# A change to a kernel

A Trainium2 kernel in Tile. Each change is traced through the code before it is run; then its result is given, and at the end why.

## The inputs

From the reference program:

~~~python
D_MODEL = 1024
BATCH = 1
SEQ = 256
DEPTH = 2
GRID_W = 64
CTX_LEN = 256
D_FF = 2816
N_MOD = 9
N_BRANCH = 3
FOURIER_GROUPS = 4
FOURIER_CH = 64
RET_HEADS = 6
RET_QK = 32
RET_V = 64
RET_CHUNK = 128
DIFF_HEADS = 6
DIFF_QK = 32
DIFF_V = 64
Q_BLOCK = 128
ROPE_BASE = 10000.0
EPS = 1e-6
F_W = FOURIER_GROUPS * FOURIER_CH
RET_QW = RET_HEADS * RET_QK
RET_VW = RET_HEADS * RET_V
DIFF_QW = DIFF_HEADS * 2 * DIFF_QK
DIFF_VW = DIFF_HEADS * DIFF_V
D_IN = F_W + 2 * RET_QW + 2 * RET_VW + 2 * DIFF_QW + DIFF_VW + N_BRANCH * D_MODEL
kernel_name = "hybrid_fourier_retention_diffattn_dit"
_drawn_inputs = setup_inputs
def setup_inputs(seed: int = 0) -> dict:
    key = jax.random.key(seed)
    ks = jax.random.split(key, 20)
    f32 = jnp.float32
    def nrm(k, shape, scale):
        return jax.random.normal(k, shape, f32) * scale
    base_logit = jnp.log(2.0 ** (5.0 + jnp.arange(RET_HEADS, dtype=f32)) - 1.0)
    return {
        "x": nrm(ks[0], (BATCH, SEQ, D_MODEL), 1.0),
        "c": nrm(ks[1], (BATCH, D_MODEL), 1.0),
        "ctx": nrm(ks[2], (BATCH, CTX_LEN, D_MODEL), 1.0),
        "c_ctx": nrm(ks[3], (D_MODEL,), 1.0),
        "w_ada": nrm(ks[4], (DEPTH, D_MODEL, N_MOD * D_MODEL), 0.5 * D_MODEL ** -0.5),
        "b_ada": nrm(ks[5], (DEPTH, N_MOD * D_MODEL), 0.02),
        "norm_g": 1.0 + nrm(ks[6], (DEPTH, 3, D_MODEL), 0.02),
        "ffn_w1": nrm(ks[7], (DEPTH, 2, D_MODEL, D_FF), D_MODEL ** -0.5),
        "ffn_w3": nrm(ks[8], (DEPTH, 2, D_MODEL, D_FF), D_MODEL ** -0.5),
        "ffn_w2": nrm(ks[9], (DEPTH, 2, D_FF, D_MODEL), D_FF ** -0.5),
        "w_in": nrm(ks[10], (DEPTH, D_MODEL, D_IN), D_MODEL ** -0.5),
        "ret_decay_logit": base_logit + nrm(ks[11], (DEPTH, 2, RET_HEADS), 0.01),
        "diff_lambda": nrm(ks[12], (DEPTH, 4, DIFF_QK), 0.1),
        "diff_subln": 1.0 + nrm(ks[13], (DEPTH, DIFF_V), 0.02),
        "w_branch_f": nrm(ks[14], (DEPTH, F_W, D_MODEL), F_W ** -0.5),
        "w_branch_r": nrm(ks[15], (DEPTH, RET_VW, D_MODEL), RET_VW ** -0.5),
        "w_branch_d": nrm(ks[16], (DEPTH, DIFF_VW, D_MODEL), DIFF_VW ** -0.5),
        "w_out": nrm(ks[17], (DEPTH, D_MODEL, D_MODEL), D_MODEL ** -0.5),
        "final_g": 1.0 + nrm(ks[18], (D_MODEL,), 0.02),
    }
def setup_inputs(seed=0):
    import zlib
    import numpy as np
    out = dict(_drawn_inputs(seed))
    spreads = {}
    factors = {'norm_g': 5.538, 'diff_subln': 26.972, 'final_g': 8.547}
    for name, (base, spread) in spreads.items():
        noise = np.random.default_rng([zlib.crc32(name.encode()), seed]).standard_normal(out[name].shape)
        drawn = base * np.exp(spread * noise) if base else spread * noise
        out[name] = jnp.asarray(drawn.astype(out[name].dtype))
    for name, factor in factors.items():
        out[name] = (out[name] * factor).astype(out[name].dtype)
    return out
~~~

## The kernel

This version passes the check below. Parts that the changes do not touch are left out, as marked.

~~~python
import math
from contextlib import ExitStack
from itertools import zip_longest
import numpy as np
import concourse.bass as bass
import concourse.tile as tile
from concourse import mybir
from concourse._compat import with_exitstack
F32 = mybir.dt.float32
F32R = mybir.dt.float32r
AF = mybir.ActivationFunctionType
ALU = mybir.AluOpType
AX = mybir.AxisListType
P = 128
D = 1024
KD = D // P
L = 256
NTOK = 2 * L
DEPTH = 2
DFF = 2816
KF = DFF // P
NMOD = 9
GRID_W = 64
HEADS = 6
QK = 32
DV = 64
EPS = 1e-6
SCALE = QK ** -0.5
O_F, O_RQ, O_RK, O_RV, O_RG, O_DQ, O_DK, O_DV, O_GT = 0, 256, 448, 640, 1024, 1408, 1792, 2176, 2560
def _constants():
# ... lines 31 to 33 left out
    def swap(half):
        m = np.zeros((P, P), f32)
        for p in range(P):
            m[p ^ half, p] = 1.0
        return m
    out["k_perm"] = np.stack([swap(16), swap(8)], 1)
    def inv(dim):
        return (10000.0 ** (-(np.arange(0, dim, 2, dtype=f32) / f32(dim)).astype(np.float64))).astype(f32)
    t = np.arange(L)
    p = np.arange(P)
# ... lines 44 to 64 left out
    out["k_dftl"] = np.ascontiguousarray(cl.reshape(2, P, 2, L).transpose(1, 0, 2, 3)).astype(f32)
    return out
@with_exitstack
def dit_kernel(ctx: ExitStack, tc: tile.TileContext, I: dict, out: bass.AP):
    nc = tc.nc
    v, s, te, gp, sy = nc.vector, nc.scalar, nc.tensor, nc.gpsimd, nc.sync
    const = ctx.enter_context(tc.tile_pool(name="const", bufs=1))
    xp = ctx.enter_context(tc.tile_pool(name="xp", bufs=1))
    hp = ctx.enter_context(tc.tile_pool(name="hp", bufs=1))
    wr = ctx.enter_context(tc.tile_pool(name="wr", bufs=4))
    wh = ctx.enter_context(tc.tile_pool(name="wh", bufs=4))
    sm = ctx.enter_context(tc.tile_pool(name="sm", bufs=2))
    ps = ctx.enter_context(tc.tile_pool(name="ps", bufs=2, space=bass.MemoryType.PSUM))
    def psum(name):
        return ps.tile([P, 2, 512], F32, tag="ps", name=name)
    def psum_bg(name):
        return ps.tile([P, 2, 512], F32, tag="psf", name=name)
    def cload(name, shape):
        t = const.tile(shape, F32, name=name)
        sy.dma_start(t, I[name])
        return t
    ident = cload("k_ident", [P, P])
    rows = sm.tile([72, P], F32, tag="brow", name="rows", bufs=1)
    sy.dma_start(rows[0:8], I["c"].rearrange("b (k p) -> (b k) p", p=P))
    sy.dma_start(rows[8:16], I["c_ctx"].rearrange("(k p) -> k p", p=P))
    sy.dma_start(rows[16:64], I["norm_g"].rearrange("l n (k p) -> (l n k) p", p=P))
    sy.dma_start(rows[64:72], I["final_g"].rearrange("(k p) -> k p", p=P))
    ones = const.tile([P, P], F32, name="ones")
    v.memset(ones, 1.0 / D)
    bones = const.tile([P, P], F32, name="bones")
    v.memset(bones, 0.0)
    for i in range(2):
        v.memset(bones[DV * i:DV * (i + 1), DV * i:DV * (i + 1)], 1.0 / DV)
    ones32 = const.tile([P, 32], F32, name="ones32")
    v.memset(ones32, 1.0)
    eps = const.tile([P, 1], F32, name="eps")
    v.memset(eps, EPS)
    X = [xp.tile([P, KD, NTOK], F32, tag="x", name="xT")]
    dram = ctx.enter_context(tc.tile_pool(name="dram", bufs=1, space=bass.MemoryType.DRAM))
    colT = const.tile([P, 72], F32, name="colT")
    pt = psum("pt_rows")
    te.transpose(pt[:, 0, 0:72], rows[0:72, :], ident[0:72, 0:72])
    v.tensor_copy(colT, pt[:, 0, 0:72])
    cs = const.tile([P, KD, 2], F32, name="cs")
    s.activation(cs, colT[:, 0:16].rearrange("p (t k) -> p k t", t=2), AF.Silu)
    ng = colT[:, 16:64].rearrange("p (l n k) -> p l n k", l=2, n=3)
    fg = colT[:, 64:72]
    modT, biasT = [], []
    for l in range(DEPTH):
        modT.append(const.tile([P, NMOD, KD, 2], F32, name=f"modT{l}"))
        biasT.append(const.tile([P, NMOD * KD], F32, name=f"biasT{l}"))
    amod = [const.tile([P, 3, KD, 2], F32, name=f"amod{l}") for l in range(DEPTH)]
    gmod = [const.tile([P, 2, KD, 2], F32, name=f"gmod{l}") for l in range(DEPTH)]
    def load_bias(l):
        br = sm.tile([72, P], F32, tag="brow", name=f"brow{l}", bufs=1)
        sy.dma_start(br, I["b_ada"][l].rearrange("(k p) -> k p", p=P))
        pb = psum_bg(f"pb{l}")
        te.transpose(pb[:, 0, 0:72], br, ident[0:72, 0:72])
        v.tensor_copy(biasT[l], pb[:, 0, 0:72])
    def modulated(l, m):
        if m % 3 == 1:
            n = m // 3
            v.scalar_tensor_tensor(amod[l][:, n], modT[l][:, m], 1.0, ng[:, l, n].unsqueeze(2).to_broadcast([P, KD, 2]),
                                   op0=ALU.add, op1=ALU.mult)
        if m in (2, 8):
            v.tensor_scalar_mul(gmod[l][:, m // 8], modT[l][:, m], 0.5)
    def ada_first(l, hf, pool, c32):
        pa = psum_bg(f"pa{l}")
        for k in range(KD):
            w = wr.tile([P, 2, 512], F32, tag="wr", name="wada")
            sy.dma_start(w, I["w_ada"][l, k * P:(k + 1) * P, 0:2 * D]
                         .rearrange("p (m h c) -> p m h c", m=2, h=2)[:, :, hf])
            for m in range(2):
                te.matmul(pa[32 * m:32 * m + 32, 0, :], c32[:, k, :], w[:, m], start=(k == 0), stop=(k == KD - 1),
                          tile_position=(0, 32 * m))
            yield
        mrow = pool.tile([64, 512], F32, tag="mrow", name="mrow")
        v.tensor_copy(mrow, pa[0:64, 0, :])
# ... lines 143 to 149 left out
        v.scalar_tensor_tensor(amod[l][:, 0, k4], modT[l][:, 1, k4], 1.0,
                               ng[:, l, 0, k4].unsqueeze(2).to_broadcast([P, 4, 2]), op0=ALU.add, op1=ALU.mult)
        yield
    def ada(l, m, pool):
        acc = pool.tile([P, 2, D], F32, tag="aacc", name="aacc")
        for k in range(KD):
            w = wr.tile([P, D], F32, tag="wr", name="wada")
            sy.dma_start(w, I["w_ada"][l, k * P:(k + 1) * P, m * D:(m + 1) * D])
            for t in range(2):
                if k == 0:
                    v.tensor_scalar_mul(acc[:, t], w, cs[:, k, t:t + 1])
                else:
                    v.scalar_tensor_tensor(acc[:, t], w, cs[:, k, t:t + 1], acc[:, t], op0=ALU.mult, op1=ALU.add)
            yield
        pa = psum_bg(f"pa{l}_{m}")
        for q in range(4):
            te.matmul(pa[32 * q:32 * q + 32, 0, :], ones32, acc[:, q % 2, (q // 2) * 512:(q // 2 + 1) * 512],
                      start=True, stop=True, tile_position=(0, 32 * q))
        mrow = pool.tile([P, 512], F32, tag="mrow", name="mrow")
# ... lines 169 to 175 left out
        modulated(l, m)
        yield
    pending = []
    def background(n):
        while n > 0 and pending:
            try:
                next(pending[0])
                n -= 1
            except StopIteration:
                pending.pop(0)
    def weave(main, fill, share):
        due = 0.0
        live = True
        for _ in main:
            due += share
            while live and due >= 1:
                due -= 1
                live = next(fill, "end") != "end"
        for _ in fill:
            pass
    def split(srcs, nk, n, own=None):
        pool, tag = own or (wh, "w")
        raw = wr.tile([P, nk, n], F32, tag="wr", name="wraw")
        o = 0
        for src in srcs:
            wd = src.shape[-1]
            sy.dma_start(raw[:, :, o:o + wd], src)
            o += wd
        if tag == "v":
            hi, lo = (pool.tile([P, 3, NTOK], F32R, tag=f"v{i}", name=x).rearrange("p a b -> p (a b)")[:, 0:nk * n]
                      .rearrange("p (k n) -> p k n", k=nk) for i, x in enumerate(("whi", "wlo")))
        else:
            hi = pool.tile([P, nk, n], F32R, tag=tag + "hi", name="whi")
            lo = pool.tile([P, nk, n], F32R, tag=tag + "lo", name="wlo")
        split_act(hi, lo, raw)
        return hi, lo
    def rowsof(w, k0, nk, c0, n):
        return w[k0 * P:(k0 + nk) * P, c0:c0 + n].rearrange("(k p) n -> p k n", p=P)
    def mm3(o, wt, k, c0, x, start, stop):
        hi, lo = wt
        xh, xl = x
        a, b = hi[:, k, c0:c0 + P], lo[:, k, c0:c0 + P]
        te.matmul(o, a, xh, start=start, stop=False)
        te.matmul(o, a, xl, start=False, stop=False)
        te.matmul(o, b, xh, start=False, stop=stop)
    def split_act(hi, lo, src):
        s.copy(hi, src)
        v.tensor_tensor(lo, src, hi.bitcast(F32), ALU.subtract)
    def rsqrt(y, t, ms):
        s.activation(y, ms, AF.Abs_reciprocal_sqrt, bias=eps)
        v.tensor_tensor(t, y, y, ALU.mult)
        v.scalar_tensor_tensor(t, ms, EPS, t, op0=ALU.add, op1=ALU.mult)
        v.tensor_scalar(t, t, -0.5, 1.5, op0=ALU.mult, op1=ALU.add)
        v.tensor_tensor(y, y, t, ALU.mult)
    class Stats:
        def __init__(self, name):
            self.name, self.n = name, [0, 0]
            self.acc = sm.tile([P, NTOK], F32, tag="acc", name=f"acc_{name}", bufs=1)
            self.rstd = sm.tile([P, NTOK], F32, tag="rstd", name=f"rstd_{name}", bufs=1)
        def add(self, k, t):
# ... lines 236 to 238 left out
            else:
                sq = sm.tile([P, L], F32, tag="sq", name="sq")
# ... lines 241 to 243 left out
            if self.n[t] == KD:
                ms = psum(f"ms_{self.name}{t}")[:, 0, 0:L]
                te.matmul(ms, ones, self.acc[:, c], start=True, stop=True)
                tmp = sm.tile([P, L], F32, tag="sq", name="rtmp")
                rsqrt(self.rstd[:, c], tmp, ms)
    def norm_mod(st, l, n, nt, hhi, hlo, ks=range(KD)):
        for t in range(nt // L):
            c = slice(t * L, (t + 1) * L)
            for k in ks:
                h = sm.tile([P, L], F32, tag="h", name="h")
                v.tensor_tensor(h, X[0][:, k, c], st.rstd[:, c], ALU.mult)
                s.activation(h, h, AF.Identity, scale=amod[l][:, n, k, t:t + 1], bias=modT[l][:, 3 * n, k, t:t + 1])
                split_act(hhi[:, k, c], hlo[:, k, c], h)
    def residual(gate, d, t, acc):
        c = slice(t * L, (t + 1) * L)
        v.scalar_tensor_tensor(X[0][:, d, c], acc[:, c], gate[:, d, t:t + 1], X[0][:, d, c],
                               op0=ALU.mult, op1=ALU.add)
    def product(acc, chunks, x, nt, apart=False, outer=False, tiles=2):
        xh, xl = x
        last = chunks[-1][1] + chunks[-1][2] - 1
        for c in ([slice(t * L, (t + 1) * L) for t in range(nt // L)] if apart else [slice(0, nt)]):
            for ms in ([(m,) for m in range(tiles)] if outer else [range(tiles)]):
                for wt, k0, n in chunks:
                    for k in range(n):
                        for m in ms:
                            mm3(acc[:, m, c], wt, k, m * P, (xh[:, k0 + k, c], xl[:, k0 + k, c]),
                                k0 + k == 0, k0 + k == last)
            yield
    def run(gen):
        for _ in gen:
            pass
    def new_h(name):
        return (hp.tile([P, KD, NTOK], F32R, tag="hhi", name=f"hhi_{name}"),
                hp.tile([P, KD, NTOK], F32R, tag="hlo", name=f"hlo_{name}"))
    def load(w, kt, c0, r0=0, pool=None, tags=()):
        return [(split([rowsof(w, r0 + k, min(4, kt - k), c0, 2 * P)], min(4, kt - k), 2 * P,
                       pool and (pool, tags[k // 4])), k, min(4, kt - k))
                for k in range(0, kt, 4)]
    def to_residual(w, kt, x, nt, gate, st, pool, tags, r0=0):
        for cg in range(4):
            acc = psum("py")
            last = st is not None and cg == 3
            if last:
                chunks = load(w, kt, cg * 2 * P, r0, pool, tags)
                for t, _ in enumerate(product(acc, chunks, x, nt, apart=True, outer=True)):
                    for d in range(2):
                        residual(gate, 2 * cg + d, t, acc[:, d])
                        st.add(2 * cg + d, t)
            else:
                for k in range(0, kt, 4):
                    n = min(4, kt - k)
                    wt = split([rowsof(w, r0 + k, n, cg * 2 * P, 2 * P)], n, 2 * P)
                    for i in range(n):
                        for m in range(2):
                            mm3(acc[:, m, 0:nt], wt, i, m * P, (x[0][:, k + i, 0:nt], x[1][:, k + i, 0:nt]),
                                k + i == 0, k + i == kt - 1)
                    yield
                for t in range(nt // L):
                    for d in range(2):
                        residual(gate, 2 * cg + d, t, acc[:, d])
                        if st is not None:
                            st.add(2 * cg + d, t)
    def ffn(l, f, nt, st, mods, rest=None):
# ... lines 307 to 312 left out
        with tc.tile_pool(name=f"ffn{l}{f}", bufs=1) as fp:
            steps = (ada(*m, fp) for m in mods)
            pending[:] = [x for x in steps]
            total = len(mods) * (KD + 1)
            state = [0, 0]
            def tick():
                state[0] += 1
                want = min(total, -(-total * state[0] // 56))
                background(want - state[1])
                state[1] = max(want, state[1])
            for half, (g0, g1) in enumerate(((0, 6), (6, 11))):
                nk = 2 * (g1 - g0)
                ghi = fp.tile([P, 12, NTOK], F32R, tag="ghi", name="ghi")
                glo = fp.tile([P, 12, NTOK], F32R, tag="glo", name="glo")
                for g in range(g0, g1):
                    p1, p3 = psum("p1"), psum_bg("p3")
                    if g == 0 and rest is not None:
                        for k0 in (0, 4):
                            wts = [split([rowsof(w, k0, 4, 0, 2 * P)], 4, 2 * P) for w in (w1, w3)]
                            for _ in zip(rest, range(KD if k0 == 0 else 1)):
                                pass
                            norm_mod(st, l, 2 * f, nt, hhi, hlo, range(k0, k0 + 4))
# ... lines 335 to 340 left out
                    elif g == 0:
                        for _ in zip_longest(*[product(acc, c, (hhi, hlo), nt, apart=True) for acc, c in zip((p1, p3), first)]):
                            pass
                    else:
                        for acc, w in ((p1, w1), (p3, w3)):
                            run(product(acc, load(w, KD, g * 2 * P), (hhi, hlo), nt))
                            tick()
                            tick()
                    j = slice(2 * (g - g0), 2 * (g - g0) + 2)
                    gt = fp.tile([P, 2, NTOK], F32, tag="gt", name="gt")[:, :, 0:nt]
                    s.activation(gt, p1[:, :, 0:nt], AF.Silu)
                    v.tensor_tensor(gt, gt, p3[:, :, 0:nt], ALU.mult)
                    split_act(ghi[:, j, 0:nt], glo[:, j, 0:nt], gt)
                for _ in to_residual(w2, nk, (ghi, glo), nt, gmod[l][:, f], st if half else None, fp, ("a", "b", "c"), 2 * g0):
                    tick()
        return st
    mixer_consts = {}
    def load_mixer_consts():
        mixer_consts.update(perm=cload("k_perm", [P, 2, P]), rope=cload("k_rope", [P, 4, L]),
                            dist=cload("k_dist", [P, 384]))
    lgs, lams, slns = [], [], []
    def mixer_scalars(l):
        z = sm.tile([P, 12], F32, tag="z", name="z")
        sy.dma_start(z, I["ret_decay_logit"][l].rearrange("a h -> (a h)").unsqueeze(0).to_broadcast([P, 12]))
        e = sm.tile([P, 12], F32, tag="z1", name="z1")
        v.tensor_scalar_mul(e, z, -1.0)
        v.tensor_tensor(e, e, z, ALU.min)
        s.activation(e, e, AF.Exp)
        r = sm.tile([P, 12], F32, tag="z2", name="z2")
        v.tensor_scalar_add(r, e, 2.0)
        v.reciprocal(r, r)
        v.tensor_tensor(r, r, e, ALU.mult)
        r2 = sm.tile([P, 12], F32, tag="z3", name="z3")
        v.tensor_tensor(r2, r, r, ALU.mult)
        q = sm.tile([P, 12], F32, tag="z4", name="z4")
        v.memset(q, 1.0 / 17)
        for i in range(7, -1, -1):
            v.tensor_tensor(q, q, r2, ALU.mult)
            v.tensor_scalar_add(q, q, 1.0 / (2 * i + 1))
        v.tensor_tensor(q, q, r, ALU.mult)
        lg = const.tile([P, 4, 12], F32, name=f"lg{l}")
        v.tensor_scalar_min(z, z, 0.0)
        v.scalar_tensor_tensor(lg[:, 0], q, -2.0, z, op0=ALU.mult, op1=ALU.add)
        v.tensor_scalar_mul(lg[:, 1], lg[:, 0], -1.0)
        v.tensor_scalar_mul(lg[:, 2], lg[:, 0], float(L))
        lgs.append(lg)
        lv = sm.tile([P, 4, QK], F32, tag="lv", name="lv")
        sy.dma_start(lv, I["diff_lambda"][l].rearrange("a d -> (a d)").unsqueeze(0).to_broadcast([P, 4 * QK]))
        pr = sm.tile([P, 2, QK], F32, tag="lvp", name="lvp")
        v.tensor_tensor(pr, lv[:, 0:4:2], lv[:, 1:4:2], ALU.mult)
        ls = sm.tile([P, 2], F32, tag="lvs", name="lvs")
        v.reduce_sum(ls, pr, axis=AX.X)
        s.activation(ls, ls, AF.Exp)
        lam_init = 0.8 - 0.6 * math.exp(-0.3 * l)
        nlam = const.tile([P, 1], F32, name=f"nlam{l}")
        v.tensor_tensor(nlam, ls[:, 1:2], ls[:, 0:1], ALU.subtract)
        v.tensor_scalar_add(nlam, nlam, -lam_init)
        lams.append(nlam)
        sl = const.tile([P, 1], F32, name=f"subln{l}")
        for i in range(2):
            sy.dma_start(sl[64 * i:64 * i + 64], I["diff_subln"][l].unsqueeze(1))
        v.tensor_scalar_mul(sl, sl, 1.0 - lam_init)
        slns.append(sl)
    def mixer(l, nq, st):
        nt = NTOK
        nqt = nq // P
        lg, nlam, sln = lgs[l], lams[l], slns[l]
# ... lines 408 to 410 left out
        def hx(k, n):
            return hhi[:, k, 0:n], hlo[:, k, 0:n]
        later = []
        def drain():
            while later:
                later.pop(0)()
        def proj(segs, n, evac, get=psum, apart=False):
            width = sum(wd for sg in segs for _, wd in sg)
            acc = get("pj")
            runs = []
            for sg in segs:
                for c0, wd in sg:
                    if runs and runs[-1][0] + runs[-1][1] == c0:
                        runs[-1][1] += wd
                    else:
                        runs.append([c0, wd])
            def weights(c):
                return split([rowsof(win, 4 * c, 4, c0, wd) for c0, wd in runs], 4, width)
            if apart:
                chunks = [(weights(c), 4 * c, 4) for c in range(2)]
                yield
                for _ in product(acc, chunks, (hhi, hlo), n, apart=True, tiles=len(segs)):
                    yield
            else:
                for c in range(2):
                    wt = weights(c)
                    for k in range(4):
                        kk = 4 * c + k
                        for j in range(len(segs)):
                            mm3(acc[:, j, 0:n], wt, k, j * P, hx(kk, n), kk == 0, kk == KD - 1)
                    drain()
                    if c == 0:
                        yield
            for j in range(len(segs)):
                evac(j, acc[:, j, 0:n])
            yield
        with tc.tile_pool(name=f"mx{l}", bufs=1) as mp:
            br = [mp.tile([P, n, nq], F32, name=f"br{i}_{l}") for i, n in enumerate((2, 3, 3))]
            mixed = mp.tile([P, KD, nq], F32, name=f"mixed{l}")
            ml = ExitStack()
            mq = ml.enter_context(tc.tile_pool(name=f"mq{l}", bufs=1))
            mt = ml.enter_context(tc.tile_pool(name=f"mt{l}", bufs=2))
            def roped(dst, a, n, which, parts):
                rt = mt.tile([P, 2, L], F32, tag="rt", name="rt")
                raw, t1 = rt[:, 0], rt[:, 1]
                s.copy(raw, a[:, 0:L])
                if n > L:
                    for t, (p0, p1) in zip(dst, parts):
                        s.copy(t[0:p1 - p0, L:n], a[p0:p1, L:n])
                def rotate():
                    pp = psum_bg("pp")
                    te.matmul(pp[:, 0, 0:L], perm[:, which], raw, start=True, stop=True)
                    v.tensor_tensor(t1, raw, rope[:, 2 * which], ALU.mult)
                    v.tensor_tensor(raw, pp[:, 0, 0:L], rope[:, 2 * which + 1], ALU.mult)
                    for t, (p0, p1) in zip(dst, parts):
                        v.tensor_tensor(t[0:p1 - p0, 0:L], t1[p0:p1], raw[p0:p1], ALU.add)
                later.append(rotate)
            rqt = mq.tile([P, 2, NTOK], F32, tag="aT0", name="rq")
            rkt = mq.tile([P, 2, NTOK], F32, tag="aT1", name="rk")
            rq, rk = [rqt[:, 0], rqt[:, 1]], [rkt[:, 0], rkt[:, 1]]
            def rev(j, a):
                if j == 0:
                    roped([rq[0]], a, nq, 0, [(0, P)])
                else:
                    roped([rk[0]], a, nt, 0, [(0, P)])
            first = [proj([[(O_RQ, P)], [(O_RK, P)]], nt, rev, apart=True),
# ... lines 477 to 481 left out
            st = Stats(f"m{l}")
            shared = nq > L
            if shared:
                kept = dram.tile([P, KD, NTOK], F32, name="kept")
                sy.dma_start(kept, X[0])
            for _ in zip_longest(*first):
                pass
            def proj_tok(c0, dst):
                accs = [psum("pv"), psum_bg("pv")]
                for c in range(KD // 2):
# ... lines 492 to 499 left out
                            te.matmul(o, hlo[:, kk, ts], hi[:, k], start=False, stop=(kk == KD - 1))
                    if c == 1:
                        drain()
                for j in range(4):
                    s.copy(dst[:, j], accs[j // 2][:, j % 2, 0:384])
            rv = mq.tile([P, 4, HEADS * DV], F32, tag="v0", name="rv")
            proj_tok(O_RV, rv)
            dv = mq.tile([P, 4, HEADS * DV], F32, name="dv")
            proj_tok(O_DV, dv)
            dq = [mq.tile([P, nq], F32, name=f"dq{j}") for j in range(3)]
            dk = [mq.tile([P, NTOK], F32, name=f"dk{j}") for j in range(3)]
            uT, rg = br[2][:, 0:2], mixed[:, 4:7]
            def projections():
                yield from proj([[(O_DK, P)], [(O_DK + P, P)]], nt,
                                lambda j, a: roped([dk[j]], a, nt, 1, [(0, P)]), psum_bg)
                yield from proj([[(O_F, P)], [(O_F + P, P)]], nq,
                                lambda j, a: s.copy(uT[:, j, 0:nq], a), psum_bg)
                yield from proj([[(O_RG, P)], [(O_RG + P, P)]], nq,
                                lambda j, a: s.activation(rg[:, j, 0:nq], a, AF.Silu), psum_bg)
                yield from proj([[(O_DQ, P)], [(O_DQ + P, P)]], nq,
                                lambda j, a: roped([dq[j]], a, nq, 1, [(0, P)]), psum_bg)
                yield from proj([[(O_RG + 2 * P, P)]], nq,
                                lambda j, a: s.activation(rg[:, 2, 0:nq], a, AF.Silu), psum_bg)
                yield from proj([[(O_DK + 2 * P, P)]], nt,
                                lambda j, a: roped([dk[2]], a, nt, 1, [(0, P)]), psum_bg)
                yield from proj([[(O_DQ + 2 * P, P)]], nq,
                                lambda j, a: roped([dq[2]], a, nq, 1, [(0, P)]), psum_bg)
                drain()
            def fourier():
                dftc = wr.tile([P, 2, P], F32, tag="wr", name="dftc")
                sy.dma_start(dftc, I["k_dftc"])
                dftl = wr.tile([P, 2, 2, L], F32, tag="wr", name="dftl")
                sy.dma_start(dftl, I["k_dftl"])
                fa = mixed.rearrange("p k n -> p (k n)")[:, 0:nqt * 512].rearrange("p (t a b c) -> p t a b c", t=nqt, a=2, b=2)
                for tt in range(nqt):
                    pf = psum("pf")
                    for ct in range(2):
                        te.matmul(pf[:, 0, ct * 256:(ct + 1) * 256], uT[:, ct, tt * P:(tt + 1) * P],
                                  dftc.rearrange("p a b -> p (a b)"), start=True, stop=True)
                    s.copy(fa[:, tt].rearrange("p a b c -> p (a b c)"), pf[:, 0])
                for t in range(nq // L):
                    pf = psum("pf2")
                    for ct in range(2):
                        for lt in range(2):
                            for cs in range(2):
                                te.matmul(pf[:, ct, 0:L], fa[:, 2 * t + lt, ct, cs], dftl[:, lt, cs],
                                          start=(lt == 0 and cs == 0), stop=(lt == 1 and cs == 1))
                    v.tensor_copy(br[0][:, :, t * L:(t + 1) * L], pf[:, :, 0:L])
            def readout(n, finish):
                for j in range(3):
                    o = br[n][:, j, 0:nq]
                    tmp = mt.tile([P, 2, NTOK], F32, tag="big", name="osq")
                    y, t = tmp[:, 0, 0:nq], tmp[:, 1, 0:nq]
                    s.activation(y, o, AF.Square)
                    ms = psum("po")[:, 0, 0:nq]
                    te.matmul(ms, bones, y, start=True, stop=True)
                    rsqrt(y, t, ms)
                    finish(j, o, y)
            def retention():
                for j in range(HEADS // 2):
                    masks = []
                    mask = mq.tile([P, 4, 384], F32, tag="v1", name="mask")
                    for h in (2 * j, 2 * j + 1):
                        lf, lb = slice(h, h + 1), slice(6 + h, 7 + h)
                        m1, m2 = mask[:, 2 * (h % 2)], mask[:, 2 * (h % 2) + 1]
                        m3 = mt.tile([P, 384], F32, tag="m3", name="m3", bufs=1)
                        v.tensor_scalar(m1, dist, 0.0, lg[:, 0, lf], op0=ALU.max, op1=ALU.mult)
                        v.tensor_scalar(m2, dist, 0.0, lg[:, 1, lb], op0=ALU.min, op1=ALU.mult)
                        v.tensor_tensor(m1, m1, m2, ALU.add)
                        s.activation(m1, m1, AF.Exp)
                        v.tensor_tensor(m1[:, P:2 * P], m1[:, P:2 * P], ident, ALU.add)
                        s.activation(m2, dist, AF.Exp, scale=lg[:, 0, lf], bias=lg[:, 2, lf])
                        s.activation(m3, dist, AF.Exp, scale=lg[:, 1, lb], bias=lg[:, 2, lb])
                        v.tensor_tensor(m2, m2, m3, ALU.add)
                        masks.append((m1, m2))
                    for t in range(nq // L):
                        keys = (0, 1, 2, 3) if t == 0 else (2, 3)
                        sds = []
                        for i in range(2):
                            h = 2 * j + i
                            hq, hk = (rq[0], rk[0]) if h < 4 else (rq[1], rk[1])
                            pb = slice(32 * (h % 4), 32 * (h % 4) + 32)
                            pS = psum("pS")
                            sd = mt.tile([P, 4, L], F32, tag="big", name="sd")
                            for n, jt in enumerate(keys):
                                te.matmul(pS[:, n // 2, (n % 2) * L:(n % 2 + 1) * L], hk[pb, jt * P:(jt + 1) * P],
                                          hq[pb, t * L:(t + 1) * L], start=True, stop=True)
                            for n, jt in enumerate(keys):
                                o = pS[:, n // 2, (n % 2) * L:(n % 2 + 1) * L]
                                w0 = P - P * (jt % 2)
                                mk = masks[i][0 if jt // 2 == t else 1]
                                v.scalar_tensor_tensor(sd[:, n], o, SCALE, mk[:, w0:w0 + L], op0=ALU.mult, op1=ALU.mult)
                            sds.append(sd)
                            yield
                        pO = psum("pO")
                        for n, jt in enumerate(keys):
                            for i in range(2):
                                te.matmul(pO[DV * i:DV * (i + 1), 0, 0:L], rv[:, jt, (2 * j + i) * DV:(2 * j + i + 1) * DV],
                                          sds[i][:, n], start=(n == 0), stop=(n == len(keys) - 1),
                                          tile_position=(0, DV * i))
                        v.tensor_copy(br[1][:, j, t * L:(t + 1) * L], pO[:, 0, 0:L])
                        yield
            def retention_out(j, o, y):
                v.tensor_tensor(y, y, rg[:, j, 0:nq], ALU.mult)
                v.tensor_tensor(o, o, y, ALU.mult)
            weave(retention(), projections(), 0.8 if nq > L else 1.5)
            fourier()
            readout(1, retention_out)
            def stacked(j):
                if shared:
                    both = xp.tile([P, KD, NTOK], F32R, tag="x", name="qk")
                    qs, ks = both[:, 0:4], both[:, 4:8]
                else:
                    qs = mq.tile([P, 4, nq], F32R, tag="qs", name="qs")
                    ks = mq.tile([P, 4, NTOK], F32R, tag="ks", name="ks")
                n = 0
                for src, dst, lows in ((dk[j], ks, (0, 0, 1)), (dq[j], qs, (0, 1, 0))):
                    w = dst.shape[-1]
                    part = [mt.tile([P, NTOK], F32R, tag="rt", name=f"part{i}")[:, 0:w] for i in range(2)]
                    split_act(part[0], part[1], src)
                    for hm in range(4):
                        for a in range(3):
                            o, i = dst[32 * a:32 * a + 32, hm], part[lows[a]][32 * hm:32 * hm + 32].bitcast(F32)
                            (s.copy, v.tensor_copy, gp.tensor_copy)[n % 3](o, i)
                            n += 1
                return qs, ks
            def attention():
                late = None
                for j in range(HEADS // 2):
                    if late is not None:
                        pv = late()
                        yield
                        pv()
                        late = None
                    qs, ks = stacked(j)
                    yield
                    for t in range(nq // L):
                        k0, nk = (0, 4) if t == 0 else (2, 2)
                        aT = [mq.tile([P, 4, L], F32, tag=f"aT{i}", name=f"aT{i}") for i in range(2)]
                        for it in range(2):
                            for i in range(2):
                                ts = slice(t * L + it * P, t * L + (it + 1) * P)
                                pS = psum("pD")
                                nm = mt.tile([P, 2], F32, tag="nm", name="nm")
                                sums = mt.tile([P, 2], F32, tag="sums", name="sums")
                                ex = mt.tile([P, 2, 512], F32, tag="big", name="ex")
                                for m in range(2):
                                    te.matmul(pS[:, m, 0:nk * P], qs[0:96, 2 * i + m, ts],
                                              ks[0:96, 2 * i + m, k0 * P:(k0 + nk) * P], start=True, stop=True)
                                v.reduce_max(nm, pS[:, :, 0:nk * P], axis=AX.X)
                                v.tensor_scalar_mul(nm, nm, -SCALE)
# ... lines 651 to 658 left out
                                def values(j=j, t=t, it=it, i=i, k0=k0, nk=nk, ex=ex, aT=aT):
                                    pT = psum("pT")
                                    for kt in range(nk):
                                        te.transpose(pT[:, 0, kt * P:(kt + 1) * P], ex[:, 1, kt * P:(kt + 1) * P], ident)
                                    s.copy(aT[i][:, 0:nk, it * P:(it + 1) * P],
                                           pT[:, 0, 0:nk * P].rearrange("p (k t) -> p k t", k=nk))
                                    if it == 0 or i == 0:
                                        return None
                                    def pv():
                                        for kt in range(nk):
                                            for i in range(2):
                                                h = 2 * j + i
                                                te.matmul(pT[DV * i:DV * (i + 1), 1, 0:L],
                                                          dv[:, k0 + kt, h * DV:(h + 1) * DV], aT[i][:, kt],
                                                          start=(kt == 0), stop=(kt == nk - 1),
                                                          tile_position=(0, DV * i))
                                        v.tensor_copy(br[2][:, j, t * L:(t + 1) * L], pT[:, 1, 0:L])
                                    return pv
                                if late is not None:
                                    pv = late()
                                    yield
                                    if pv is not None:
                                        pv()
                                yield
                                late = values
                pv = late()
                yield
                pv()
                yield
            def attention_out(j, o, y):
                v.scalar_tensor_tensor(o, o, sln, y, op0=ALU.mult, op1=ALU.mult)
            wb = [(I["w_branch_f"][l], 2), (I["w_branch_r"][l], 3), (I["w_branch_d"][l], 3)]
            def merged(n, get, pool):
                w, nk = wb[n]
                bh = pool.tile([P, 3, NTOK], F32R, tag="v0", name="bh")[:, 0:nk, 0:nq]
                bl = pool.tile([P, 3, NTOK], F32R, tag="v1", name="bl")[:, 0:nk, 0:nq]
                split_act(bh, bl, br[n][:, :, 0:nq])
                late = None
                for d in range(0, KD, 2):
                    acc = get("pg")
                    for c in range(2):
                        wt = split([rowsof(win, 4 * c, 4, O_GT + n * D + d * P, 256)], 4, 256)
                        for k in range(4):
# ... lines 702 to 704 left out
                            if k == 1:
                                yield
                        if c == 0 and late is not None:
                            late()
                        yield
                    gts = [pool.tile([P, NTOK], F32, tag=f"g{m}", name="gt")[:, 0:nq] for m in range(2)]
                    for m in range(2):
                        gate(gts[m], acc[:, m, 0:nq])
                    wt = split([rowsof(w, 0, nk, d * P, 256)], nk, 256)
                    def branch(d=d, gts=gts, wt=wt):
                        acc = get("pb")
                        for m in range(2):
                            for k in range(nk):
                                mm3(acc[:, m, 0:nq], wt, k, m * P, (bh[:, k], bl[:, k]), k == 0, k == nk - 1)
                        for m in range(2):
                            o, gt = mixed[:, d + m, 0:nq], gts[m]
                            if n == 0:
                                v.tensor_tensor(o, gt, acc[:, m, 0:nq], ALU.mult)
                            else:
                                v.tensor_tensor(gt, gt, acc[:, m, 0:nq], ALU.mult)
                                v.tensor_tensor(o, o, gt, ALU.add)
# ... lines 726 to 728 left out
            def gate(o, a):
                s.activation(o, a, AF.Sigmoid)
            def fills():
                yield from merged(0, psum_bg, mq)
                yield from merged(1, psum_bg, mq)
# ... lines 734 to 736 left out
            if shared:
                X[0] = xp.tile([P, KD, NTOK], F32, tag="x", name="xT")
                sy.dma_start(X[0], kept)
            with tc.tile_pool(name=f"mm{l}", bufs=1) as mm:
                run(merged(2, psum_bg, mm))
                mhi = mm.tile([P, KD, NTOK], F32R, name="mhi")
                mlo = mm.tile([P, KD, NTOK], F32R, name="mlo")
# ... lines 744 to 749 left out
    with tc.tile_pool(name="xin", bufs=1) as xi:
        c32 = xi.tile([P, KD, 32], F32, name="c32")
        v.memset(c32, 0.0)
        v.tensor_copy(c32[:, :, 0:2], cs)
        with tc.tile_pool(name="xl", bufs=1) as xl:
            xr = [xl.tile([P, D], F32, name=f"xr{t}") for t in range(4)]
# ... lines 756 to 777 left out
    with tc.tile_pool(name="outp", bufs=2) as op:
        xg = op.tile([P, KD, L], F32, name="xg")
        for k in range(KD):
            v.scalar_tensor_tensor(xg[:, k], X[0][:, k, 0:L], fg[:, k:k + 1], st.rstd[:, 0:L], op0=ALU.mult, op1=ALU.mult)
        for t in range(2):
# ... lines 783 to 785 left out
            ot = op.tile([P, D], F32, tag="ot", name="ot")
            s.copy(ot, pt.rearrange("p a b -> p (a b)"))
            sy.dma_start(out[0, t * P:(t + 1) * P, :], ot)
_INS = ["x", "c", "ctx", "c_ctx", "w_ada", "b_ada", "norm_g", "ffn_w1", "ffn_w3", "ffn_w2", "w_in",
        "ret_decay_logit", "diff_lambda", "diff_subln", "w_branch_f", "w_branch_r", "w_branch_d", "w_out", "final_g"]
def kernel(**inputs):
# ... lines 792 to 798 left out
    for name, a in arrays.items():
        args[name] = nc.dram_tensor(name, a.shape, mybir.dt.from_np(a.dtype), kind="ExternalInput").ap()
    o = nc.dram_tensor("out", (1, L, D), F32, kind="ExternalOutput").ap()
# ... lines 802 to 806 left out
~~~

## The check

Each version is built for the chip and then run in the instruction-level simulator with its race detector on. The run must end, and the outputs must be finite and agree with the reference within bounds. A version can fail by a data race, a semaphore race, a deadlock, NaN or inf, wrong values, a read of memory that it has not written, or a refusal by the build. The simulator fills memory that was never written with NaN and refuses most reads of bytes that still belong to an earlier tile. Tile gives a tile its slot at its first write; tiles of one tag take their slots in the order in which the code first writes them, while other ready work may be reordered; a deadlock over slots is found when the kernel is built.

## Change 1, to the kernel above

~~~diff
--- before.py
+++ after.py
@@ -509,6 +509,28 @@
             dq = [mq.tile([P, nq], F32, name=f"dq{j}") for j in range(3)]
             dk = [mq.tile([P, NTOK], F32, name=f"dk{j}") for j in range(3)]
             uT, rg = br[2][:, 0:2], mixed[:, 4:7]
+            stacks = {}
+            def stacked(j):
+                ENG = (s.copy, v.tensor_copy, gp.tensor_copy)
+                if shared:
+                    both = xp.tile([P, KD, NTOK], F32R, tag="x", name="qk")
+                    qs, ks = both[:, 0:4], both[:, 4:8]
+                else:
+                    qs = mq.tile([P, 4, nq], F32R, tag="qs", name="qs")
+                    ks = mq.tile([P, 4, NTOK], F32R, tag="ks", name="ks", bufs=2)
+                stacks[j] = (qs, ks)
+                n = 0
+                for src, dst, lows in ((dk[j], ks, (0, 0, 1)), (dq[j], qs, (0, 1, 0))):
+                    w = dst.shape[-1]
+                    part = [mt.tile([P, NTOK], F32R, tag="rt", name=f"part{i}")[:, 0:w] for i in range(2)]
+                    split_act(part[0], part[1], src)
+                    for hm in range(4):
+                        for a in range(3):
+                            o, i = dst[32 * a:32 * a + 32, hm], part[lows[a]][32 * hm:32 * hm + 32].bitcast(F32)
+                            ENG[n % len(ENG)](o, i)
+                            n += 1
+                        if hm % 2:
+                            yield
             def projections():
                 yield from proj([[(O_DK, P)], [(O_DK + P, P)]], nt,
                                 lambda j, a: roped([dk[j]], a, nt, 1, [(0, P)]), psum_bg)
@@ -518,6 +540,7 @@
                                 lambda j, a: s.activation(rg[:, j, 0:nq], a, AF.Silu), psum_bg)
                 yield from proj([[(O_DQ, P)], [(O_DQ + P, P)]], nq,
                                 lambda j, a: roped([dq[j]], a, nq, 1, [(0, P)]), psum_bg)
+                yield from stacked(0)
                 yield from proj([[(O_RG + 2 * P, P)]], nq,
                                 lambda j, a: s.activation(rg[:, 2, 0:nq], a, AF.Silu), psum_bg)
                 yield from proj([[(O_DK + 2 * P, P)]], nt,
@@ -605,24 +628,6 @@
             weave(retention(), projections(), 0.8 if nq > L else 1.5)
             fourier()
             readout(1, retention_out)
-            def stacked(j):
-                if shared:
-                    both = xp.tile([P, KD, NTOK], F32R, tag="x", name="qk")
-                    qs, ks = both[:, 0:4], both[:, 4:8]
-                else:
-                    qs = mq.tile([P, 4, nq], F32R, tag="qs", name="qs")
-                    ks = mq.tile([P, 4, NTOK], F32R, tag="ks", name="ks")
-                n = 0
-                for src, dst, lows in ((dk[j], ks, (0, 0, 1)), (dq[j], qs, (0, 1, 0))):
-                    w = dst.shape[-1]
-                    part = [mt.tile([P, NTOK], F32R, tag="rt", name=f"part{i}")[:, 0:w] for i in range(2)]
-                    split_act(part[0], part[1], src)
-                    for hm in range(4):
-                        for a in range(3):
-                            o, i = dst[32 * a:32 * a + 32, hm], part[lows[a]][32 * hm:32 * hm + 32].bitcast(F32)
-                            (s.copy, v.tensor_copy, gp.tensor_copy)[n % 3](o, i)
-                            n += 1
-                return qs, ks
             def attention():
                 late = None
                 for j in range(HEADS // 2):
@@ -631,8 +636,11 @@
                         yield
                         pv()
                         late = None
-                    qs, ks = stacked(j)
-                    yield
+                    if shared and j > 0:
+                        yield from stacked(j)
+                    qs, ks = stacks[j]
+                    if not shared and j < 2:
+                        yield from stacked(j + 1)
                     for t in range(nq // L):
                         k0, nk = (0, 4) if t == 0 else (2, 2)
                         aT = [mq.tile([P, 4, L], F32, tag=f"aT{i}", name=f"aT{i}") for i in range(2)]
~~~

### Trace

1. The hunks, in order.
- Hunk 1: `stacked` moves above `projections` and becomes a generator. It adds the dict `stacks`, gives tag "ks" `bufs=2` (tag "qs" keeps the one slot of `mq`), and yields after `hm` 1 and 3. It touches `dk[j]`, `dq[j]`, tag "rt" of `mt` (two slots), tag "x" of `xp` (one slot), tags "qs" and "ks".
- Hunk 2: `yield from stacked(0)` enters `projections` directly after the `O_DQ` projection.
- Hunk 3: the old `stacked` is removed. It held no explicit wait.
- Hunk 4: `attention` calls `stacked(j)` for `j > 0` when `shared`, reads `stacks[j]`, and, when not `shared`, calls `stacked(j + 1)` for `j < 2` before the score matmuls of head pair `j`.

2. Who writes `dk[0]` before the moved read `split_act(part[0], part[1], src)`?
The first `proj` of `projections` evacuates with `roped([dk[j]], a, nt, 1, ...)`, `n = nt = 512`. `roped` writes columns 256:512 at once (`s.copy(t[0:p1 - p0, L:n], a[p0:p1, L:n])`) and puts `rotate` on `later`. The next `proj` (`O_F`) runs `drain()` after `c == 0`, so `rotate` writes `dk[0][:, 0:256]` and `dk[1][:, 0:256]` there. All of `dk[0]` is traced as written three projections before `stacked(0)`, so this read is covered.

3. Who writes `dq[0]` before the same read?
The `O_DQ` projection runs `c = 0`, `drain()`, yield, `c = 1`, `drain()`, and only then `evac(j, acc[:, j, 0:n])` for `j = 0, 1`, then yields. Each `evac` is `roped([dq[j]], a, nq, 1, ...)`. It writes `raw` by `s.copy(raw, a[:, 0:L])`, writes `dq[j][:, 256:512]` only `if n > L`, and ends with `later.append(rotate)`. The one writer of `dq[j][:, 0:256]` is `v.tensor_tensor(t[0:p1 - p0, 0:L], t1[p0:p1], raw[p0:p1], ALU.add)` inside `rotate`.
Does a `drain()` come between the append and the read? `stacked` has none. `retention`, which `weave` interleaves, has none. The next one is inside the `O_RG + 2 * P` projection, which now follows `stacked(0)`. In the old code `stacked(0)` ran in `attention`, after the closing `drain()` of `projections`.
So `s.copy(hi, src)` with `src = dq[0]` is traced before the write of columns 0:256. With `nq = 512` half of `dq[0]` is unwritten at that read; with `nq = 256` all of it is. Tile orders by access history, so `rotate` would be made to follow this read. In a run this is a read of unwritten memory.

4. Tag "rt", two slots, in trace order around the new call.
- `rtA`: `rt` of `dq[0]`, first written by `s.copy(raw, a[:, 0:L])` in `evac(0)`.
- `rtB`: `rt` of `dq[1]`, first written in `evac(1)`.
- `part0`, `part1` for `dk[0]`: first written by `s.copy(hi, src)` and `v.tensor_tensor(lo, ...)`.
- `part0'`, `part1'` for `dq[0]`: the same two lines, second trip.
Sizes agree: `[P, 2, 256]` and `[P, 512]` of four bytes are 2048 bytes each.
`rtA` and `rtB` take both slots; the earlier pair for `dk[0]`, `dk[1]` was finished by the drain in step 2. `rtA` is released after all its accessors, the last being the `ALU.add` of its `rotate`. `part0` therefore needs the release of `rtA` or `rtB`.

5. Can those releases come?
`rotate` of `rtA` writes `dq[0][:, 0:256]`. By step 3 that write is traced after the reads of `dq[0]` in `s.copy(part0', dq[0])` and `v.tensor_tensor(part1', dq[0], part0', subtract)`, so it must follow both. Those two are the first writes of `part0'` and `part1'`, and each needs a slot. They come, in tag order, after `part0` and `part1`.
`rotate` of `rtB` writes `dq[1][:, 0:256]`, which `stacked(0)` does not read. Reordering of ready work may let it finish and free one slot. Take that best case: one slot is held by `rtA`, one is free. `part0` takes the free slot. `part1` is written by `v.tensor_tensor(lo, src, hi.bitcast(F32), ALU.subtract)`, which reads `part0`, so `part0` cannot be released before `part1` has a slot. The only other slot is that of `rtA`, whose release waits on the reads of `dq[0]` into `part0'` and `part1'`, which stand behind `part1`.
The cycle: `part1` waits for a slot, the slot waits for `rotate` of `rtA`, `rotate` waits for the read of `dq[0]`, and that read waits for a slot behind `part1`. With `nq = 512`, `w = dst.shape[-1]` is 512 and the read covers columns 0:512; with `nq = 256` it covers 0:256. Both overlap the write, so the cycle holds in each layer and on every schedule.

6. Tag "x" when `shared`: does the earlier `both` collide with `X[0]`?
`sy.dma_start(kept, X[0])` reads `X[0]` at the start of the mixer, and `X[0]` is replaced later by `X[0] = xp.tile(...)` and refilled from `kept`. No printed line between reads the old `X[0]`; lines 408 to 410 and 477 to 481 are left out and precede that DMA. The slot passes to `both` once the old tile's readers end. For `j = 1, 2`, `stacked(j)` stands before its own score matmuls and after those of `j - 1`, so the single slot changes hands in order.

7. Tags "qs" and "ks" when not `shared`.
Trip `j = 0`: `qs, ks = stacks[0]`, then `stacked(1)` writes a second "ks" tile (second slot, free) and a second "qs" tile, which needs the single slot. The first "qs" tile is read by `te.matmul(pS[:, m, 0:nk * P], qs[0:96, 2 * i + m, ts], ...)`, traced later. Those matmuls read only `stacks[0]`, and the printed lines give them no use of tag "rt", so the waiting copies could be passed by ready work. The weave of `attention` with `fills` (lines 734 to 736) and lines 651 to 658 are left out, so a second cycle here is possible but not established. Trip `j = 1` repeats this with the third "ks" tile waiting for the first; trip `j = 2` stacks nothing. `dq[1]`, `dq[2]`, `dk[1]`, `dk[2]` are complete by then through the closing `drain()`.

8. Operands and space.
The copies keep their engines, their SBUF operands and their partition starts 0, 32, 64, 96; `gp.tensor_copy` has no PSUM operand. `n % len(ENG)` equals `n % 3`. The second "ks" slot adds 4 × 512 × 4 = 8192 bytes per partition in the layer that is not `shared`; the total cannot be formed, since pools are partly left out, so a refusal for space stays open as a lesser possibility.

9. Weighing.
Two faults come from the missing drain before `stacked(0)`. The read of unwritten `dq[0][:, 0:256]` (step 3) is certain, but it would show only in the simulator. The slot cycle on tag "rt" (steps 4 and 5) is also certain and is met earlier, because a deadlock over slots is found when the kernel is built. The "qs" wait and the added 8 KiB are only possible. The forecast is a deadlock found at build, on the two slots of tag "rt".

Verdict before the run: it deadlocks (chance of passing: 2 in 100).

### Result

The version deadlocked.

~~~text
DeadlockException: Deadlock detected!
Tile part1_3985 (needed by I-3987, InstTensorTensor from kernel.py::223) is waiting for a slot of tag 'rt' of pool 'mt0' (bufs=2); all of that tag's slots are held by part0_3984, rt_3965.
Tile whi_4560 (needed by I-4562, InstTensorCopy from kernel.py::222) is waiting for a slot of tag 'whi' (without tag= or offset=, a tile's tag is its name) of pool 'wh' (bufs=4); all of that tag's slots are held by whi_4337, whi_4407, whi_4490, whi_4497.
Tile wraw_4794 (needed by I-4795, InstDMACopy from kernel.py::202) is waiting for a slot of tag 'wr' of pool 'wr' (bufs=4); all of that tag's slots are held by wraw_4558, wraw_4630, wraw_4637, wraw_4704.
Tile bh_4988 (needed by I-4990, InstTensorCopy from kernel.py::222) is waiting for a slot of tag 'v0' of pool 'mq0' (bufs=1); all of that tag's slots are held by bh_4330.
If the tiles on a line above must be live at the same time, raise bufs= for their tag or give some of them another tag.
  line 810, in kernel: with tile.TileContext(nc) as tc:
~~~

## Trying a fix

Steps 3 to 5 found this: `part1_3985` waits for tag 'rt' of pool 'mt0', held by `part0_3984` and `rt_3965`, the tile whose `rotate` is still undrained. The 'whi', 'wr' and 'v0' lines likely follow from it. A drain must precede `stacked(0)`.

~~~diff
--- before.py
+++ after.py
@@ -541,4 +541,5 @@
                 yield from proj([[(O_DQ, P)], [(O_DQ + P, P)]], nq,
                                 lambda j, a: roped([dq[j]], a, nq, 1, [(0, P)]), psum_bg)
+                drain()
                 yield from stacked(0)
                 yield from proj([[(O_RG + 2 * P, P)]], nq,
~~~

With `drain()` first, both rotations are traced before `split_act` reads `dq[0]`, so the columns are written and both 'rt' slots can be released. In the second layer `stacked(1)` waits for the single "qs" slot, but the score matmuls that free it need no 'rt' tile. There "qs" and two "ks" slots take 20480 bytes, against 19456 saved by the smaller `br`, `mixed` and `dq`. About 1 KiB above the first layer probably fits; left-out lines keep some risk. Chance of passing: 85 in 100.

The patched version passed the check.

The run confirms that one `drain()` before `yield from stacked(0)` cures the fault; it was not run on a chip. It also shows that the single "qs" slot and the second "ks" slot cause no deadlock or refusal. Which layer has the smaller `nq` rests on left-out lines. The patch keeps the whole change and only rotates `dq[0]` and `dq[1]` earlier. Moving the call behind the `O_RG + 2 * P` projection, which drains, is another place.

## Why change 1 failed

The rule is the check's: tiles of one tag are first written in code order, so a holder whose release needs a later read, itself standing behind a waiting tile of that tag, is never released if no other slot of the tag can come free for that tile. Before the change the closing `drain()` of `projections` protected these lines: every `rotate` was traced before `attention` first called `stacked`, although `part` used tag "rt" then too.

On a chip. The build stops while the instructions are being ordered, so no program exists and nothing reaches a chip.

The trace in hindsight. Step 5 decided it: one slot freed by the `rotate` of `dq[1]`, `part0` in it, `part1` blocked. Which `rt` tile the message shows follows from the code. The unwritten read of step 3 was never reached in a run; the drain of the patched version removes it along with the cycle. The "qs" wait of step 7 rested on left-out lines; the patched version keeps one slot and passed, so it forms no cycle there. The space doubt of step 8 is settled as well: the patched version keeps the second "ks" slot and was built.

To carry over. When a call is moved earlier in a kernel that defers work through a list such as `later`, check that a `drain()` still stands between the append and each moved read of what the deferred work writes. Then count the tiles of the shared tag that must be live together, deferred holders included, against `bufs`.
